# A change to a kernel

A Trainium2 kernel in raw Bass. Each change is traced through the code before it is run; then its result is given, and at the end why.

## The inputs

From the reference program:

~~~python
D_MODEL = 1024
BATCH = 1
SEQ = 1024
DEPTH = 2
CHUNK = 64
Q_BLOCK = 128
HEAD_DIM = 64
EPS = 1e-5
NEG = -1e30
A_HEADS = 4
A_V_DIM = 2 * HEAD_DIM
B_HEADS = 4
B_KV_HEADS = 2
B_GROUP = B_HEADS // B_KV_HEADS
B_WINDOW = 128
B_WIN_CHUNKS = B_WINDOW // CHUNK
C_HEADS = 4
N_ALIBI = A_HEADS + B_HEADS
D_MIX = A_HEADS * A_V_DIM + B_HEADS * HEAD_DIM + C_HEADS * HEAD_DIM
D_FF = 4 * D_MODEL
SPLIT_SIZES = (
    A_HEADS * 2 * HEAD_DIM,
    A_HEADS * 2 * HEAD_DIM,
    A_HEADS * A_V_DIM,
    B_HEADS * HEAD_DIM,
    B_KV_HEADS * HEAD_DIM,
    B_KV_HEADS * HEAD_DIM,
    C_HEADS * HEAD_DIM,
    C_HEADS * HEAD_DIM,
    C_HEADS * HEAD_DIM,
    C_HEADS,
)
D_IN = sum(SPLIT_SIZES)
kernel_name = "hybrid_diff_swa_sink_fox_block"
_drawn_inputs = setup_inputs
def setup_inputs(seed: int = 0) -> dict:
    key = jax.random.key(seed)
    ks = jax.random.split(key, 13)
    nrm = jax.random.normal
    f32 = jnp.float32
    x = nrm(ks[0], (BATCH, SEQ, D_MODEL), f32)
    w_in = nrm(ks[1], (DEPTH, D_MODEL, D_IN), f32) * D_MODEL ** -0.5
    a_lambda = 0.1 * nrm(ks[2], (DEPTH, 4, HEAD_DIM), f32)
    a_subln = 1.0 + 0.02 * nrm(ks[3], (DEPTH, A_V_DIM), f32)
    b_sinks = 0.5 * nrm(ks[4], (DEPTH, B_HEADS), f32)
    c_fbias = 3.0 + 0.5 * nrm(ks[5], (DEPTH, C_HEADS), f32)
    w_out = nrm(ks[6], (DEPTH, D_MIX, D_MODEL), f32) * D_MIX ** -0.5
    g_mix = 1.0 + 0.02 * nrm(ks[7], (DEPTH, D_MODEL), f32)
    g_mlp = 1.0 + 0.02 * nrm(ks[8], (DEPTH, D_MODEL), f32)
    w_up = nrm(ks[9], (DEPTH, D_MODEL, D_FF), f32) * D_MODEL ** -0.5
    w_down = nrm(ks[10], (DEPTH, D_FF, D_MODEL), f32) * D_FF ** -0.5
    g_final = 1.0 + 0.02 * nrm(ks[11], (D_MODEL,), f32)
    return {"x": x, "w_in": w_in, "a_lambda": a_lambda, "a_subln": a_subln, "b_sinks": b_sinks,
            "c_fbias": c_fbias, "w_out": w_out, "g_mix": g_mix, "g_mlp": g_mlp,
            "w_up": w_up, "w_down": w_down, "g_final": g_final}
def setup_inputs(seed=0):
    import zlib
    import numpy as np
    out = dict(_drawn_inputs(seed))
    spreads = {}
    factors = {'a_subln': 4.618, 'b_sinks': 37.517, 'g_final': 23.147, 'c_fbias': 22.976, 'g_mlp': 4.792}
    for name, (base, spread) in spreads.items():
        noise = np.random.default_rng([zlib.crc32(name.encode()), seed]).standard_normal(out[name].shape)
        drawn = base * np.exp(spread * noise) if base else spread * noise
        out[name] = __import__('jax').numpy.asarray(drawn.astype(out[name].dtype))
    for name, factor in factors.items():
        out[name] = (out[name] * factor).astype(out[name].dtype)
    return out
~~~

## The kernel

This version passes the check below. Parts that the changes do not touch are left out, as marked.

~~~python
import math
from contextlib import ExitStack
import numpy as np
import concourse.bass as bass
from concourse import mybir
F32 = mybir.dt.float32
F32R = mybir.dt.float32r
ALU = mybir.AluOpType
ACT = mybir.ActivationFunctionType
AX = mybir.AxisListType
P = 128
BANK = 512
KB = 1024
# ... lines 14 to 22 left out
        self.step, self.first, self.half = step, first, half
        self.values = None
        self.pieces, self.ends, self.ended, self.split = [], None, None, []
# ... lines 26 to 30 left out
        self.second = False
def hybrid_encoder(nc, x, w_in, a_lambda, a_subln, b_sinks, c_fbias, w_out, g_mix, g_mlp,
                   w_up, w_down, g_final, out):
    _, S, D = x.shape
    DEPTH = w_in.shape[0]
    HD = a_lambda.shape[2]
# ... lines 37 to 41 left out
    NC = D // P
# ... lines 43 to 63 left out
    Q, K, V_ = 0, 1, 2
    SLABS = [None, (0, Q), (0, K), (0, V_), (1, Q), (2, K), (2, Q), (2, V_)]
    for p in range(3, PAIRS):
        SLABS += [(p, Q), (p, K), (p, V_)]
    IN = len(SLABS)
# ... lines 69 to 71 left out
    NPARTIAL = 4
    OFIN = [4, 5, 0, 1, 6, 2, 7, 3]
    FINAL_OUT_PS = [0, 1, 3, 0, 1, 3, 0, 1]
    NPLAIN = 2
    NP = (F // P - NPLAIN) // 2
# ... lines 77 to 80 left out
    FFN_LOAD, FFN_DONE, FFN_EVAC = IN + 9, IN + 8, IN + NPARTIAL + 8
# ... lines 82 to 191 left out
    for n, s in enumerate(slots):
        if s.ends is not None and s.ends < IN:
            p, kind = SLABS[s.ends]
# ... lines 195 to 210 left out
    H = S // 2
    PROD = 7
    P1, P5, P6, P2, P7, P3, P4 = range(PROD)
    T1, T2, T3, T4 = range(4)
    C11, C22, C12, C21 = range(4)
# ... lines 216 to 231 left out
    for g in range(STEPS):
# ... lines 233 to 248 left out
        sums += {(P1, P7): 1, (P5, P6): 2, (P3, P2): 1, (P4, P4): 0}[kinds(g)]
    NSUMS, TILE_LOADS = sums, tile_turns
    x_rows = x[0].rearrange("(b p) d -> p b d", p=P)
# ... lines 252 to 258 stand in the diff
        def sem(name):
            return ctx.enter_context(nc.semaphore(name))
        base = (nc.sbuf_base + 31) // 32 * 32
        def place(name, shape, offset, dtype=F32):
            return nc.alloc_sbuf_tensor_at(name, shape, dtype, offset=base + offset)
        W_AT, REGION_AT, PT_AT = 0, (20 * KB, 84 * KB), 148 * KB
        RMS_AT, TMP_AT, GATE_AT, X_AT, T_AT = 156 * KB, 160 * KB, 164 * KB, 168 * KB, 200 * KB
# ... lines 266 to 283 left out
        ring = [place("ring0", [P, S], PT_AT), place("ring1", [P, S], PT_AT + 4 * KB)]
        gate_tmp = place("gate_tmp", [P, S], PT_AT)
        causal_raw = place("causal_raw", [P, P], PT_AT)
        lam_raw = place("lam_raw", [P, DEPTH * 4 * HD], PT_AT + 4 * KB)
        lam_prod_place = place("lam_prod", [P, DEPTH * 2 * HD], PT_AT + 6 * KB)
        sq_sum = place("sq_sum", [P, S], TMP_AT)
        part = place("part", [P, S], TMP_AT)
        xw_hi = place("xw_hi", [P, 2, NPARTIAL, P], RMS_AT, F32R)
        inv_rms = place("inv_rms", [P, S], RMS_AT)
        cum = place("cum", [P, S], GATE_AT)
# ... lines 294 to 300 stand in the diff
        d_hi = [place(f"d_hi{i}", [P, NC, P], at, F32R) for i, at in enumerate(d_at)]
        d_lo = [place(f"d_lo{i}", [P, NC, P], at + 4 * KB, F32R) for i, at in enumerate(d_at)]
        b_hi = [place(f"b_hi{r}", [P, 16, H], REGION_AT[r], F32R) for r in range(2)]
        b_lo = [place(f"b_lo{r}", [P, 16, H], REGION_AT[r] + 32 * KB, F32R) for r in range(2)]
        b_raw = [place(f"b_raw{r}", [P, 16, H], REGION_AT[r] + 32 * KB) for r in range(2)]
        a_hi, a_lo, t_hi, t_lo, t_raw, c_block, c_pair, s_sum, t2_tile = [], [], [], [], [], [], [], [], []
        for l in range(DEPTH):
            z = (DONE * l + FFN_DONE + NPLAIN) % 2
# ... lines 309 to 323 left out
        cursor = [T_AT]
        def small(name, shape, dtype=F32):
            t = place(name, shape, cursor[0], dtype)
            cursor[0] += (4 * int(np.prod(shape[1:])) + 31) // 32 * 32
            assert base + cursor[0] <= nc.sbuf_usable_end
            return t
        ident_raw = place("ident_raw", [P, P], PT_AT + 7 * KB)
# ... lines 331 to 337 stand in the diff
        param = small("param", [P, 64])
        mix_gain = small("mix_gain", [P, DEPTH * NC])
        q_scale = small("q_scale", [P, PAIRS])
# ... lines 341 to 362 left out
        ps = [ctx.enter_context(nc.psum_tensor(f"ps{i}", [P, 2 * BANK], F32)) for i in range(4)]
# ... lines 364 to 424 left out
        a_summed = sem("a_summed")
        a_hi_done = sem("a_hi_done")
        a_split = sem("a_split")
        product = sem("product")
# ... lines 429 to 433 left out
        ring_stored = [sem(f"ring_stored{i}") for i in range(2)]
        c_stored = {b: sem(f"c_stored{b}") for b in (C11, C22, C21)}
        t13_made = sem("t13_made")
        t2_made = sem("t2_made")
        t4_made = sem("t4_made")
        t13_stored = sem("t13_stored")
        t2_stored = sem("t2_stored")
# ... lines 441 to 447 stand in the diff
        b_split = sem("b_split")
        d_loaded = [sem(f"d_loaded{t}") for t in range(4)]
        d_summed = sem("d_summed")
# ... lines 451 to 463 left out
        def pair_bank(n, which):
            if n % 2 == 0:
                return ps[2][:, 0:BANK] if which == "Z" else ps[3][:, 0:BANK] if which == "X" else ps[3][:, BANK:2 * BANK]
# ... lines 467 to 479 stand in the diff
                engine.wait_ge(slab_done, DONE * l + FFN_DONE + NPLAIN)
        def a_source(l, i):
            first, second = slice(0, P), slice(P, 2 * P)
            return {P1: a_raw[:, 0, :, first], P2: a_raw[:, 1, :, first], P4: a_raw[:, 1, :, second],
                    P5: s_sum[l][0][:], P6: s_sum[l][1][:], P7: s_sum[l][2][:], P3: s_sum[l][0][:]}[i]
        def raw_of(g, side):
            name = {P1: "A11", P7: "A21", P5: "A21", P6: "A11", P3: "S2", P2: "A12", P4: "A22b" if side else "A22"}[kinds(g)[side]]
# ... lines 487 to 496 left out
        def _(sp):
# ... lines 498 to 507 left out
            def load(l, n, parts):
                if LOADS * l or not isinstance(n, int) or n:
                    sp.wait_ge(w_split, LOADS * l + n)
                if l and n == 0:
                    sp.wait_ge(d_split, UNITS * l)
                for dst, src in parts:
                    sp.dma_start(dst, src).then_inc(w_loaded, 16)
            def halves_of(src):
                h = NC // 2
                return [(w_raw[:, h:NC], src[:, h:NC]), (w_raw[:, 0:h], src[:, 0:h])]
            for l in range(DEPTH):
                win = w_dram(w_in, l)
                def load_proj(s):
                    if s == 0:
                        return load(l, s, halves_of(win[:, :, D_IN - P:D_IN]))
                    p, kind = SLABS[s]
# ... lines 524 to 560 left out
                up = w_dram(w_up, l).rearrange("p c (m n) -> m p c n", n=P)
                up_pair = w_up[l].rearrange("(h c p) n -> h p c n", p=P, h=2)
                down = w_down[l].rearrange("(g c p) (m n) -> g m p c n", p=P, c=NC, n=P)
                def load_a(n, h):
                    if n == 0:
                        sp.wait_ge(ss_done, 2 * l + 1)
                        sp.wait_ge(last_done, NPARTIAL * (l + 1))
                        if l:
                            sp.wait_ge(a_split, products(l - 1, NP - 1, P4))
                    else:
                        sp.wait_ge(a_split, products(l, n - 1, P6 if h == 0 else P4))
                    at = (NPLAIN + 2 * n) * P
# ... lines 573 to 579 stand in the diff
                    sp.wait_ge(u_squared, (NPLAIN + 4 * NP) * l + NPLAIN + 4 * n + b + 1)
                    sp.dma_start(kept({C11: P1, C22: P3, C21: P2}[b], n), c_block[l][b]).then_inc(c_stored[b], 16)
                both_t = b_saved[0:2].rearrange("i d p n s -> d n p i s")
                far_t = far[:].rearrange("p (i s) -> p i s", i=2)
                def store_t13(n):
                    sp.wait_ge(t13_made, NP * l + n + 1)
                    sp.dma_start(both_t[(n + 1) // 2, (n + 1) % 2], far_t).then_inc(t13_stored, 16)
                def store_t2(n):
                    sp.wait_ge(t2_made, NP * l + n + 1)
                    sp.dma_start(kept(P6, n), t2_tile[l][:]).then_inc(t2_stored, 16)
# ... lines 590 to 611 stand in the diff
                    f, m = g // 4, g % 4
# ... lines 613 to 623 stand in the diff
                        how, at, before = last
                        if how == "sum":
                            sp.wait_ge(d_summed, NSUMS * l + at + 1)
                        else:
                            sp.wait_ge(d_split, UNITS * l + at + 1)
                        if how == "kept":
                            sp.wait_ge(d_kept[before % 4], 16 * (2 * l + (before // 4 >= 3) + 1))
                    group = PHASES[f][1 if name == "A22b" else 0][1]
                    if name == "S2":
                        sp.wait_ge(d_kept[m], 16 * (2 * l + group + 1))
                        src = s_saved[l, group, m]
                    else:
                        half, col = int(name[2]) - 1, (2 * m + int(name[1]) - 1) * P
                        src = down[half, :, NC * group:NC * (group + 1), col:col + P]
                    sp.dma_start(d_raw[t][:], src).then_inc(d_loaded[t], 16)
# ... lines 639 to 643 left out
                def load_b(f, j):
# ... lines 645 to 648 left out
                    if f == 0:
                        sp.wait_ge(product, products(l, NP - 1, (P5, P6, P7, P4)[j // 2]))
                    elif f == 1:
                        sp.wait_ge(product, products(l, NP - 1, P4))
                        if j == 0:
                            sp.wait_ge(c_stored[C11], 16 * NP * (l + 1))
                            sp.wait_ge(t13_made, NP * (l + 1))
                        elif j == 1:
                            sp.wait_ge(c_stored[C22], 16 * NP * (l + 1))
                            sp.wait_ge(t2_made, NP * (l + 1))
                        elif j == 3:
                            sp.wait_ge(t2_stored, 16 * NP * (l + 1))
# ... lines 661 to 663 left out
                    stored = {P1: c_stored[C11], P3: c_stored[C22], P2: c_stored[C21], P5: t13_stored, P7: t13_stored,
                              P6: t2_stored, P4: t4_stored}[i]
# ... lines 666 to 713 stand in the diff
                store_t13(NP - 1)
                load_d(1, "A21")
                store_block(NP - 1, C21)
                store_t2(NP - 1)
                store_t4(NP - 1)
# ... lines 719 to 739 left out
        def _(pool):
# ... lines 741 to 756 left out
            def norm_squares(n):
                for k in range(NC):
# ... lines 759 to 765 left out
                    else:
                        pool.wait_ge(sq_added, NC * n + k)
                        nc.gpsimd.tensor_tensor(sq_sum[:], sq_sum[:], source[:], ALU.add).then_inc(sq_added, 1)
            for l in range(DEPTH):
# ... lines 770 to 792 left out
                nc.gpsimd.tensor_tensor(xw_lo[:].rearrange("p i k n -> p (i k) n"), w_raw[:, 0:2 * NPARTIAL],
                                        xw_hi[:].rearrange("p i k n -> p (i k) n").bitcast(F32),
                                        ALU.subtract).then_inc(w_split, 1)
                low_weights(EXTRA + 1)
                low_weights(EXTRA + 2)
# ... lines 798 to 804 stand in the diff
                norm_squares(2 * l + 1)
        @block.scalar
        def _(act):
            A = nc.scalar
            def split_load(l, n):
                act.wait_ge(w_loaded, 32 * LOADS * l + 32 * n + 32)
                if n == EXTRA:
                    A.activation(xw_hi[:].rearrange("p i k n -> p (i k) n"), w_raw[:, 0:2 * NPARTIAL],
                                 ACT.Copy).then_inc(w_hi_done, 1)
# ... lines 814 to 819 left out
                A.activation(w_hi[:, w_slot(l, d)], w_raw[:], ACT.Copy).then_inc(w_hi_done, 1)
            def prepare(n, k, c, h_hi, gain, square=True):
                A.activation(h_hi[:, c], xt[:, c], ACT.Copy,
                             scale=param[:, bass.ds(gain, 1)]).then_inc(h_hi_done, 1)
                if square:
                    if NC * n + k >= 2:
                        act.wait_ge(sq_added, NC * n + k - 1)
                    A.activation(ring[k % 2][:], xt[:, c], ACT.Square).then_inc(squared, 1)
# ... lines 828 to 832 left out
            def rms_to_rows(n):
                act.wait_ge(rms_spread, n + 1)
                A.activation(inv_rms[:], ps[2][:], ACT.Copy).then_inc(rms_out, 1)
# ... lines 836 to 843 left out
            for c in range(NC):
                act.wait_ge(x_ready, c + 1)
                A.activation(wide_hi[0][:, c], xt[:, c], ACT.Copy, scale=param[:, c:c + 1]).then_inc(h_hi_done, 1)
# ... lines 847 to 852 left out
            act.drain()
            A.activation(rms_col[:], row_sq[:], ACT.Sqrt, bias=eps[:, 0:1], scale=1.0 / D).then_inc(rms_done, 1)
            for l in range(DEPTH):
# ... lines 856 to 858 left out
                def part_high(s):
                    p, kind = SLABS[s]
                    if kind == V_:
                        act.wait_ge(v_turned, NTURNS * l + sum(1 for z in SLABS[1:s + 1] if z[1] == V_))
                        if ORDER[p][0] == "C":
                            A.activation(c_parts[:, kv_slot(p), :, :, 0], ps[1][:].rearrange("p (b m e) -> p b m e", m=2, e=HD),
                                         ACT.Copy).then_inc(part_hi, 1)
                            return
                        A.activation(v_parts[:, kv_slot(p), :, 0], ps[3 if s == 3 else 1][:].rearrange("p (b d) -> p b d", d=P),
                                     ACT.Copy).then_inc(part_hi, 1)
                        return
                    act.wait_ge(evacuated, EVACS * l + s + 1)
                    dst = q_hi[:, q_slot(p)] if kind == Q else k_hi[:, kv_slot(p)]
                    A.activation(dst, part[:], ACT.Copy).then_inc(part_hi, 1)
# ... lines 873 to 880 left out
                act.drain()
                A.activation(g_tmp, g_tmp, ACT.Exp, scale=-1.0)
                act.drain()
# ... lines 884 to 909 left out
                def half_high(half):
                    act.wait_ge(turned, NHALF * l + half.index + 1)
                    bank = bank_of(l, half)
                    src = ps[2][:, BANK * bank:BANK * bank + half.blocks * P]
# ... lines 914 to 920 left out
                    A.activation(pt_hi[:, bank, 0:half.blocks], src.rearrange("p (b q) -> p b q", q=P),
                                 ACT.Copy).then_inc(pt_hi_done, 1)
# ... lines 923 to 941 left out
                for s in slots:
                    if s.ended is not None and s.ended < IN:
                        part_high(s.ended)
                    ahead = s.half and s.half.slab is None and s.step % NQ >= 4
# ... lines 946 to 974 left out
                def t_high(i):
                    act.wait_ge(t_made, 8 * l + 4 + (T1, T3, T2, T4).index(i) + 1)
                    A.activation(t_hi[l][:, i], t_raw[l][:, i], ACT.Copy).then_inc(t_hi_done, 1)
                def square_ring(m):
                    act.wait_ge(evacuated, EVACS * l + FFN_EVAC + m + 1)
                    A.activation(ring[m % 2][:], ring[m % 2][:], ACT.Square).then_inc(u_squared, 1)
                def square_block(n, b):
                    act.wait_ge(c_added, 4 * (NP * l + n) + b + 1)
                    A.activation(c_block[l][b], c_block[l][b], ACT.Square).then_inc(u_squared, 1)
                def copy_out(n, i):
                    b, bank, sign = {P1: (C11, "X", 1.0), P5: (C22, "Z", -1.0), P6: (C12, "X", 1.0)}[i]
                    act.wait_ge(product, products(l, n, i))
                    if NP * l + n:
                        if b != C12:
                            act.wait_ge(c_stored[b], 16 * (NP * l + n))
                        act.wait_ge(t2_made if b == C22 else t13_made, NP * l + n)
                    if n == 0:
                        act.wait_ge(slab_done, DONE * l + FFN_DONE + NPLAIN)
                    A.activation(c_block[l][b], pair_bank(n, bank), ACT.Copy, scale=sign).then_inc(c_copied, 1)
                def a_high(n, i):
                    free_slot(act, l, n, i)
                    if i in (P1, P2, P4):
# ... lines 997 to 1003 stand in the diff
                    t, nth, _ = raw_of(g, side)
                    if u < 3:
                        act.wait_ge(product, products(l, NP - 1, (P6, P4, P7)[u]))
                    else:
                        act.wait_ge(unit_done, UNITS * l + u - 2)
                    if i in (P5, P6, P7, P3):
                        act.wait_ge(d_summed, NSUMS * l + SUMS_AT[g] + (2 if i == P6 else 1))
                    else:
                        act.wait_ge(d_loaded[t], loaded_count(l, t, nth))
                    A.activation(d_hi[u % 3][:], d_raw[t][:], ACT.Copy).then_inc(d_hi_done, 1)
                def b_high(f, j):
                    r = region_of(l, f)
                    act.wait_ge(b_loaded[j], 16 * (NPH * l + f + 1))
                    A.activation(b_hi[r][:, 2 * j:2 * j + 2], b_raw[r][:, 2 * j:2 * j + 2], ACT.Copy).then_inc(b_hi_done, 1)
# ... lines 1018 to 1031 left out
                for c in range(NC // 2):
                    scale_t(c)
                root_mean_square(2 * l)
# ... lines 1035 to 1061 stand in the diff
                    a_high(n + 1, P2)
                    a_high(n + 1, P7)
                    square_block(n, C22)
                    a_high(n + 1, P3)
                    square_block(n, C12)
                    a_high(n + 1, P4)
                    square_block(n, C21)
# ... lines 1069 to 1111 left out
        def _(dve):
# ... lines 1113 to 1124 left out
            V.drain()
# ... lines 1126 to 1134 left out
            V.drain()
            def split_load(l, n):
                dve.wait_ge(w_hi_done, LOADS * l + n + 1)
                j = w_slot(l, load_done(n))
                V.tensor_tensor(w_lo[:, j], w_raw[:], w_hi[:, j].bitcast(F32), ALU.subtract).then_inc(w_split, 1)
            def h_low(count, hi, lo, c, gain):
                dve.wait_ge(h_hi_done, count)
                V.scalar_tensor_tensor(out=lo[:, c], in0=xt[:, c], scalar=param[:, gain:gain + 1],
                                       in1=hi[:, c].bitcast(F32), op0=ALU.mult, op1=ALU.subtract).then_inc(h_split, 1)
# ... lines 1144 to 1157 left out
            V.tensor_reduce(lam_dot[:], lam_prod, AX.X, ALU.add).then_inc(setup_dve, 1)
# ... lines 1159 to 1170 left out
            V.drain()
            for l in range(DEPTH):
# ... lines 1173 to 1175 left out
                def evacuate(s):
# ... lines 1177 to 1179 left out
                    p, kind = SLABS[s]
                    src = ps[s % 2 if s < 4 else 1]
# ... lines 1182 to 1187 left out
                def part_low(s):
                    p, kind = SLABS[s]
# ... lines 1190 to 1287 left out
                def half_low(half):
                    dve.wait_ge(pt_hi_done, NHALF * l + half.index + 1)
                    bank = bank_of(l, half)
                    src = ps[2][:, BANK * bank:BANK * bank + half.blocks * P]
# ... lines 1292 to 1305 left out
                def sum_values(t):
# ... lines 1307 to 1318 left out
                    if grp == "B":
                        dst = o_out[:, 0:2, i * P + HD * n:i * P + HD * n + HD]
                    else:
                        dst = o_out[:, p, i * P:(i + 1) * P].rearrange("p (m e) -> p m e", e=HD)
                    V.tensor_reduce(dst, both, AX.X, ALU.add).then_inc(o_summed, 1)
                def variances(n0, n1):
# ... lines 1325 to 1328 left out
                    V.drain()
                    V.scalar_tensor_tensor(out=o_inv[:, h], in0=o_sq[:, h], scalar=1.0 / P, in1=o_inv[:, h],
                                           op0=ALU.mult, op1=ALU.add).then_inc(o_var, 1)
# ... lines 1332 to 1334 left out
                def add_out(k):
                    dve.wait_ge(x_back[k], 16 * (l + 1))
                    dve.wait_ge(slab_done, DONE * l + OUT + k + 1)
                    V.tensor_tensor(xt[:, k], ps[1][:], xt[:, k], ALU.add).then_inc(evacuated, 1)
# ... lines 1339 to 1379 left out
                V.drain()
# ... lines 1381 to 1387 left out
                for f, c in enumerate(OFIN):
# ... lines 1389 to 1394 left out
                    V.tensor_tensor(xt[:, c], ps[FINAL_OUT_PS[f]][:], xt[:, c], ALU.add).then_inc(evacuated, 1)
# ... lines 1396 to 1401 left out
                def make_t(k):
# ... lines 1403 to 1409 left out
                    V.drain()
# ... lines 1411 to 1418 left out
                    V.drain()
# ... lines 1420 to 1423 left out
                def t_low(i):
                    dve.wait_ge(t_hi_done, 4 * l + i + 1)
                    V.tensor_tensor(t_lo[l][:, i], t_raw[l][:, i], t_hi[l][:, i].bitcast(F32), ALU.subtract).then_inc(t_split, 1)
                def hidden(m):
                    dve.wait_ge(slab_done, DONE * l + FFN_DONE + m + 1)
                    V.scalar_tensor_tensor(out=ring[m][:], in0=ps[m % 2][:], scalar=0.0, in1=inv_rms[:], op0=ALU.max,
                                           op1=ALU.mult).then_inc(evacuated, 1)
                def sum_a(n, k):
                    a11, a12 = a_raw[:, 0, :, 0:P], a_raw[:, 1, :, 0:P]
                    a21, a22 = a_raw[:, 0, :, P:2 * P], a_raw[:, 1, :, P:2 * P]
                    s1, s2, s3 = [t[:] for t in s_sum[l]]
                    out, x, y, op = [(s1, a21, a22, ALU.add), (s2, s1, a11, ALU.subtract), (s3, a11, a21, ALU.subtract),
                                     (s1, s2, a12, ALU.subtract)][k]
                    if k == 0:
                        for h in range(2):
                            dve.wait_ge(a_loaded[h], 16 * (NP * l + n + 1))
                        if n == 0:
                            dve.wait_ge(h_spent, l + 1)
# ... lines 1442 to 1449 stand in the diff
                    dve.wait_ge(product, products(l, n, i))
                    V.tensor_tensor(c_block[l][b], c_block[l][b], pair_bank(n, bank), op).then_inc(c_read, 1)
                def rectify(n, b):
                    rms = inv_rms[:, H * (b in (C12, C22)):H * (b in (C12, C22)) + H]
                    src = c_block[l][b]
                    if b == C21:
                        dve.wait_ge(product, products(l, n, P4))
                        if NP * l + n:
                            dve.wait_ge(t4_stored, 16 * (NP * l + n))
                        src = pair_bank(n, "X")
                    V.scalar_tensor_tensor(out=c_block[l][b], in0=src, scalar=0.0, in1=rms, op0=ALU.max,
                                           op1=ALU.mult).then_inc(c_added, 1)
                far_t = far[:].rearrange("p (i s) -> p i s", i=2)
                def squared_blocks(n, b):
                    return (NPLAIN + 4 * NP) * l + NPLAIN + 4 * n + b + 1
                def make_t13(n):
# ... lines 1466 to 1497 stand in the diff
                        dve.wait_ge(d_loaded[t], loaded_count(l, t, nth))
                        return d_raw[t][:]
                    if kinds(g) == (P1, P7):
                        a11, a21 = have("A11"), have("A21")
                        V.tensor_tensor(a21, a11, a21, ALU.subtract).then_inc(d_summed, 1)
                    elif kinds(g) == (P5, P6):
                        a22, a21 = have("A22"), have("A21")
                        V.tensor_tensor(a21, a21, a22, ALU.add).then_inc(d_summed, 1)
                        a11 = have("A11")
                        V.drain()
                        V.tensor_tensor(a11, a21, a11, ALU.subtract).then_inc(d_summed, 1)
                    elif kinds(g) == (P3, P2):
                        s2, a12 = have("S2"), have("A12")
                        V.tensor_tensor(s2, s2, a12, ALU.subtract).then_inc(d_summed, 1)
                def d_low(u):
                    t, _, _ = raw_of(u // 2, u % 2)
                    dve.wait_ge(d_hi_done, UNITS * l + u + 1)
                    V.tensor_tensor(d_lo[u % 3][:], d_raw[t][:], d_hi[u % 3][:].bitcast(F32), ALU.subtract).then_inc(d_split, 1)
                def b_low(f, j):
                    r, at = region_of(l, f), slice(2 * j, 2 * j + 2)
                    dve.wait_ge(b_hi_done, 8 * NPH * l + 8 * f + j + 1)
                    V.tensor_tensor(b_lo[r][:, at], b_raw[r][:, at], b_hi[r][:, at].bitcast(F32), ALU.subtract).then_inc(b_split, 1)
                def d_add(g, side):
# ... lines 1521 to 1528 left out
                    second = xt[:, 2 * m:2 * m + 2, H:S]
                    V.drain()
# ... lines 1531 to 1553 left out
                V.drain()
                dve.wait_ge(rms_out, 2 * l + 2)
                t_low(T1)
                sum_a(0, 0)
                V.drain()
                sum_a(0, 1)
                a_low(0, P5)
                t_low(T2)
                a_low(0, P6)
# ... lines 1563 to 1620 stand in the diff
                        b_low(0, 2)
                        b_low(0, 3)
                        d_sums(0)
                    add_block(n, C12)
                    V.drain()
                    rectify(n, C12)
                    if ahead:
# ... lines 1628 to 1639 left out
                V.drain()
# ... lines 1641 to 1645 left out
                for g in range(STEPS):
# ... lines 1647 to 1662 left out
                    if m == 1 and l + 1 < DEPTH:
                        dve.wait_ge(far_made, l + 1)
                        V.scalar_tensor_tensor(out=far[:], in0=far[:], scalar=-1.0, in1=far[:], op0=ALU.mult, op1=ALU.min)
                        V.drain()
# ... lines 1667 to 1670 left out
                V.drain()
# ... lines 1672 to 1675 left out
            V.drain()
# ... lines 1677 to 1681 left out
        def _(pe):
# ... lines 1683 to 1715 left out
            for l in range(DEPTH):
# ... lines 1717 to 1806 left out
                def turn_half(half):
# ... lines 1808 to 1810 left out
                    if half.slab is not None:
# ... lines 1812 to 1815 left out
                        src = o_out[:, half.slab]
# ... lines 1817 to 1819 left out
                    for j, b0, n in half.units:
                        if half.slab is None:
                            src = probs[:, (2 * half.step + j) % 4]
# ... lines 1823 to 1932 left out
                def up(m, between=None):
                    pe.wait_ge(w_split, LOADS * l + FFN_LOAD + 1 + m)
                    pe.wait_ge(evacuated, EVACS * l + FFN_EVAC - 1 + m)
                    z = w_slot(l, FFN_DONE + m)
                    for n, c in enumerate(range(NC) if m == NPLAIN - 1 else OFIN):
# ... lines 1938 to 1942 left out
                        if m == NPLAIN - 1 and c == NC // 2 - 1:
                            mm.then_inc(h_spent, 1)
                    mm.then_inc(slab_done, 1)
                def multiply(n, i, bank, h_hi, h_lo, start):
# ... lines 1947 to 1953 stand in the diff
                    mm.then_inc(product, 1)
                def pair(n):
                    done = NP * l + n
                    first, second, lower, upper = slice(0, H), slice(H, S), slice(0, NC // 2), slice(NC // 2, NC)
# ... lines 1958 to 1960 left out
                    if n == 1:
                        pe.wait_ge(evacuated, EVACS * l + FFN_EVAC + NPLAIN)
# ... lines 1963 to 1982 left out
                def unit(g, side):
# ... lines 1984 to 1993 left out
                    for k in range(4):
                        if m == 0:
                            pe.wait_ge(b_split, 8 * NPH * l + 8 * f + 4 * side + k + 1)
                        for j in range(2):
                            at, c = 8 * side + 2 * k + j, 2 * four[k] + j
                            w0, w1, b0, b1 = d_hi[z][:, c], d_lo[z][:, c], b_hi[r][:, at], b_lo[r][:, at]
                            first = k == 0 and j == 0 and (whole or side == 0)
# ... lines 2001 to 2038 left out
~~~

## The check

Each version is built for the chip and then run in the instruction-level simulator with its race detector on. The run must end, and the outputs must be finite and agree with the reference within bounds. A version can fail by a data race, a semaphore race, a deadlock, NaN or inf, wrong values, a read of memory that it has not written, or a refusal by the build. The simulator fills memory that was never written with NaN and refuses most reads of bytes that still belong to an earlier tile. The race detector takes semaphore waits and drains, with what follows from them, as order. Queue order serves between TensorE's matmuls and transposes, except in the row-tile case below; on another engine it does not order a compute instruction's write after an earlier compute instruction's read, whatever the distance. It also counts as data races, when nothing orders them, two engines on one PSUM bank and 32-partition quadrant, reads included; two matmuls from different row tiles of one tiling mode into one bank and quadrant; and two Pool instructions in which different Q7 cores both read or both write the same 16 partitions, the cores being counted from each operand's start partition. A wait on an engine's compute instruction covers its earlier compute instructions. Most reads of SBUF or PSUM bytes last written under another tensor's name are refused, padding included.

## Change 1, to the kernel above

~~~diff
--- before.py
+++ after.py
@@ -252,7 +252,7 @@
     out_rows = out[0].rearrange("(b p) d -> p b d", p=P)
     x_saved = nc.dram_tensor("x_saved", (P, NC, S), F32, kind="Internal").ap()
     cum_saved = nc.dram_tensor("cum_saved", (DEPTH, CH * S), F32, kind="Internal").ap()
-    plain_saved = nc.dram_tensor("plain_saved", (NPLAIN, P, S), F32, kind="Internal").ap()
+    plain_saved = nc.dram_tensor("plain_saved", (P, H), F32, kind="Internal").ap()
     b_saved = nc.dram_tensor("b_saved", (PROD, F // P // 4, P, 2, H), F32, kind="Internal").ap()
     s_saved = nc.dram_tensor("s_saved", (DEPTH, 2, 4, P, NC, P), F32, kind="Internal").ap()
     with ExitStack() as ctx:
@@ -294,7 +294,6 @@
         fold = place("fold", [P, 2 * P], GATE_AT)
         xw_lo = place("xw_lo", [P, 2, NPARTIAL, P], GATE_AT, F32R)
         a_raw = place("a_raw", [P, 2, NC // 2, 2 * P], TMP_AT)
-        v_tile = place("v_tile", [P, 4, H], TMP_AT)
         sq_one = place("sq_one", [P, S], GATE_AT)
         d_raw = [place(f"d_raw{t}", [P, NC, P], at) for t, at in enumerate((W_AT, TMP_AT, GATE_AT, RMS_AT))]
         d_at = [W_AT + 4 * KB, PT_AT, W_AT + 12 * KB]
@@ -331,7 +330,10 @@
         ident_r = small("ident_r", [P, P], F32R)
         ident = ident_r[:].bitcast(F32)
         ones = small("ones", [P, 1])
+        far_at = cursor[0]
         far = small("far", [P, S])
+        far_hi = place("far_hi", [P, NC // 2, P], far_at, F32R)
+        far_lo = place("far_lo", [P, NC // 2, P], far_at + 2 * KB, F32R)
         near = small("near", [P, 2 * P])
         causal = small("causal", [P, P], F32R)
         NPAR = (2 * DEPTH + 1) * NC
@@ -441,7 +443,6 @@
         t4_stored = sem("t4_stored")
         v_loaded = sem("v_loaded")
         v_made = sem("v_made")
-        v_raw_stored = sem("v_raw_stored")
         v_stored = sem("v_stored")
         b_loaded = [sem(f"b_loaded{j}") for j in range(8)]
         b_hi_done = sem("b_hi_done")
@@ -467,13 +468,17 @@
             return ps[1][:, 0:BANK] if which == "Z" else ps[0][:, 0:BANK] if which == "X" else ps[0][:, BANK:2 * BANK]
         def products(l, n, i):
             return PROD * (NP * l + n) + i + 1
+        def a_slot(l, n, i):
+            return (far_hi, far_lo) if (n, i) == (0, P4) else (a_hi[l][i], a_lo[l][i])
         def free_slot(engine, l, n, i):
-            if n:
+            if (n, i) == (0, P4):
+                return
+            if (n, i) == (1, P4):
+                engine.wait_ge(ring_stored[1], 32 * (l + 1))
+            elif n:
                 engine.wait_ge(product, products(l, n - 1, i))
             elif i == P3:
-                engine.wait_ge(ring_stored[0], 16 * (NPLAIN // 2) * (l + 1))
-            elif i == P4:
-                engine.wait_ge(ring_stored[1], 16 * (NPLAIN // 2) * (l + 1))
+                engine.wait_ge(ring_stored[0], 32 * (l + 1))
             elif i in (P1, P2):
                 engine.wait_ge(slab_done, DONE * l + FFN_DONE + NPLAIN - 1)
             elif i in (P6, P7):
@@ -573,7 +578,8 @@
                     sp.dma_start(a_raw[:, h], up_pair[h, :, :, at:at + 2 * P]).then_inc(a_loaded[h], 16)
                 def store_ring(m):
                     sp.wait_ge(u_squared, (NPLAIN + 4 * NP) * l + m + 1)
-                    sp.dma_start(plain_saved[m], ring[m][:]).then_inc(ring_stored[m], 16)
+                    for dst, at in ((kept(P2 if m else P1, -1), 0), (kept(P3, -1) if m else plain_saved, H)):
+                        sp.dma_start(dst, ring[m][:, at:at + H]).then_inc(ring_stored[m], 16)
                 def kept(i, n):
                     return b_saved[KEPT.index(i), (n + 1) // 2, :, (n + 1) % 2]
                 def store_block(n, b):
@@ -590,22 +596,19 @@
                 def store_t4(n):
                     sp.wait_ge(t4_made, NP * l + n + 1)
                     sp.dma_start(kept(P4, n), c_block[l][C21]).then_inc(t4_stored, 16)
-                def load_plain():
-                    sp.wait_ge(a_split, products(l, NP - 1, P4))
+                def load_plain(p, n):
+                    sp.wait_ge(t13_stored, 16 * (NP * l + n))
+                    if 4 * l + p:
+                        sp.wait_ge(v_stored, 16 * (4 * l + p))
                     for m in range(NPLAIN):
-                        sp.wait_ge(ring_stored[m], 16 * (l + 1))
-                        sp.dma_start(v_tile[:, 2 * m:2 * m + 2].rearrange("p h s -> p (h s)"), plain_saved[m]).then_inc(v_loaded, 16)
-                def store_plain():
-                    sp.wait_ge(v_loaded, 32 * (l + 1))
-                    for i, at in ((P1, 0), (P2, 2), (P3, 3)):
-                        sp.dma_start(kept(i, -1), v_tile[:, at]).then_inc(v_raw_stored, 16)
-                def store_plain_t():
-                    sp.wait_ge(v_made, 3 * l + 1)
-                    sp.dma_start(both_t[0, 0], far_t).then_inc(v_stored, 16)
-                    sp.wait_ge(v_made, 3 * l + 2)
-                    sp.dma_start(kept(P6, -1), t2_tile[l][:]).then_inc(v_stored, 16)
-                    sp.wait_ge(v_made, 3 * l + 3)
-                    sp.dma_start(kept(P4, -1), v_tile[:, 2]).then_inc(v_stored, 16)
+                        sp.wait_ge(ring_stored[m], 32 * (l + 1))
+                    first = kept((P1, P3, P3, P2)[p], -1)
+                    second = (plain_saved, plain_saved, kept(P5, -1), kept(P6, -1))[p]
+                    for src, at in ((first, 0), (second, H)):
+                        sp.dma_start(far[:, at:at + H], src).then_inc(v_loaded, 16)
+                def store_plain(p):
+                    sp.wait_ge(v_made, 4 * l + p + 1)
+                    sp.dma_start(kept((P5, P7, P6, P4)[p], -1), far[:, 0:H]).then_inc(v_stored, 16)
                 down = w_down[l].rearrange("(n t p) d -> t p n d", p=P, t=2)
                 def load_d(g, name):
                     t, nth, last = LOAD_OF[g][name]
@@ -613,11 +616,8 @@
                     if last is None:
                         if t == 0:
                             sp.wait_ge(product, products(l, NP - 1, P5))
-                        elif t == 1:
-                            sp.wait_ge(v_raw_stored, 48 * (l + 1))
-                            sp.wait_ge(v_made, 3 * l + 1)
-                        elif t == 2:
-                            sp.wait_ge(v_stored, 48 * (l + 1))
+                        elif t < 3:
+                            sp.wait_ge(a_split, products(l, NP - 1, P4))
                         else:
                             sp.wait_ge(c_added, 4 * NP * (l + 1))
                     else:
@@ -666,48 +666,51 @@
                     sp.wait_ge(stored, 16 * (NP * l + 2 * d + 1))
                     if d == 0:
                         if i in (P1, P2, P3):
-                            sp.wait_ge(v_raw_stored, 48 * (l + 1))
+                            sp.wait_ge(ring_stored[0 if i == P1 else 1], 32 * (l + 1))
                         else:
-                            sp.wait_ge(v_stored, 48 * (l + 1))
+                            sp.wait_ge(v_stored, 64 * (l + 1))
                     at = 2 * j
                     sp.dma_start(b_raw[region_of(l, f)][:, at:at + 2], b_saved[KEPT.index(i), d]).then_inc(b_loaded[j], 16)
                 for m in range(min(3, NPLAIN)):
                     load(l, FFN_LOAD + m, halves_of(up[m]))
                 load_a(0, 0)
                 load_a(0, 1)
-                for m in range(NPLAIN):
-                    store_ring(m)
-                    if m + 3 < NPLAIN:
-                        load(l, FFN_LOAD + m + 3, halves_of(up[m + 3]))
                 load_a(1, 0)
+                store_ring(0)
                 for n in range(NP - 1):
                     load_a(n + 1, 1)
-                    if n:
-                        store_t13(n - 1)
-                        store_block(n - 1, C21)
-                        store_t2(n - 1)
-                        store_t4(n - 1)
+                    if n == 0:
+                        store_ring(1)
+                        store_block(0, C11)
+                        store_block(0, C22)
+                        load_a(2, 0)
+                        continue
+                    store_t13(n - 1)
+                    store_block(n - 1, C21)
+                    store_t2(n - 1)
+                    store_t4(n - 1)
+                    if 2 <= n < 6:
+                        load_plain(n - 2, n)
                     if n + 2 < NP:
                         load_a(n + 2, 0)
+                    if 2 <= n < 6:
+                        store_plain(n - 2)
                     store_block(n, C11)
                     store_block(n, C22)
-                load_plain()
+                load_d(0, "A21")
+                load_d(1, "A11")
                 store_t13(NP - 2)
                 store_block(NP - 2, C21)
                 store_t2(NP - 2)
                 load_b(0, 0)
                 load_d(0, "A11")
                 load_b(0, 1)
-                store_plain()
                 store_t4(NP - 2)
                 load_b(0, 2)
-                store_plain_t()
                 load_b(0, 3)
-                load_d(0, "A21")
                 store_block(NP - 1, C11)
                 load_b(0, 4)
                 load_b(0, 5)
-                load_d(1, "A11")
                 store_block(NP - 1, C22)
                 load_b(0, 6)
                 load_b(0, 7)
@@ -798,7 +801,7 @@
                 norm_squares(2 * l)
                 if l + 1 < DEPTH:
                     pool.wait_ge(t13_stored, 16 * NP * (l + 1))
-                    pool.wait_ge(v_stored, 48 * (l + 1))
+                    pool.wait_ge(v_stored, 64 * (l + 1))
                     pool.wait_ge(t2_made, NP * (l + 1))
                     pool.iota(far[:], [[-1, S]], base=S - P, channel_multiplier=1,
                               allow_small_or_imprecise_dtypes=True).then_inc(far_made, 1)
@@ -997,7 +1000,7 @@
                         act.wait_ge(a_loaded[0 if i == P1 else 1], 16 * (NP * l + n + 1))
                     else:
                         act.wait_ge(a_summed, 4 * (NP * l + n) + (P5, P6, P7, P3).index(i) + 1)
-                    A.activation(a_hi[l][i][:], a_source(l, i), ACT.Copy).then_inc(a_hi_done, 1)
+                    A.activation(a_slot(l, n, i)[0][:], a_source(l, i), ACT.Copy).then_inc(a_hi_done, 1)
                 def d_high(u):
                     g, side = u // 2, u % 2
                     i = kinds(g)[side]
@@ -1035,27 +1038,33 @@
                 a_high(0, P1)
                 t_high(T1)
                 rms_to_rows(2 * l + 1)
+                t_high(T2)
+                t_high(T3)
                 a_high(0, P5)
-                t_high(T2)
                 a_high(0, P6)
                 a_high(0, P2)
                 copy_out(0, P1)
-                t_high(T3)
                 square_ring(0)
                 a_high(0, P7)
                 copy_out(0, P5)
                 t_high(T4)
                 a_high(0, P3)
+                a_high(0, P4)
                 copy_out(0, P6)
                 square_ring(1)
-                a_high(0, P4)
-                for n in range(NP - 1):
-                    if n:
-                        copy_out(n, P1)
+                a_high(1, P1)
+                square_block(0, C11)
+                square_block(0, C22)
+                square_block(0, C12)
+                a_high(1, P5)
+                square_block(0, C21)
+                for i in (P6, P2, P7, P3, P4):
+                    a_high(1, i)
+                for n in range(1, NP - 1):
+                    copy_out(n, P1)
                     a_high(n + 1, P1)
-                    if n:
-                        copy_out(n, P5)
-                        copy_out(n, P6)
+                    copy_out(n, P5)
+                    copy_out(n, P6)
                     a_high(n + 1, P5)
                     a_high(n + 1, P6)
                     square_block(n, C11)
@@ -1442,8 +1451,8 @@
                     V.tensor_tensor(out, x, y, op).then_inc(a_summed, 1)
                 def a_low(n, i):
                     dve.wait_ge(a_hi_done, products(l, n, i))
-                    V.tensor_tensor(a_lo[l][i][:], a_source(l, i), a_hi[l][i][:].bitcast(F32),
-                                    ALU.subtract).then_inc(a_split, 1)
+                    hi, lo = a_slot(l, n, i)
+                    V.tensor_tensor(lo[:], a_source(l, i), hi[:].bitcast(F32), ALU.subtract).then_inc(a_split, 1)
                 def add_block(n, b):
                     i, bank, copies, op = {C11: (P2, "Y", 1, ALU.add), C22: (P7, "X", 2, ALU.add), C12: (P3, "Z", 3, ALU.subtract)}[b]
                     dve.wait_ge(c_copied, 3 * (NP * l + n) + copies)
@@ -1466,32 +1475,25 @@
                     dve.wait_ge(u_squared, squared_blocks(n, C12))
                     if NP * l + n:
                         dve.wait_ge(t13_stored, 16 * (NP * l + n))
-                    if l or n == NP - 1:
-                        dve.wait_ge(v_stored, 48 * (l + (n == NP - 1)))
+                    pieces = 4 * l + min(max(n - 1, 0), 4)
+                    if pieces:
+                        dve.wait_ge(v_stored, 16 * pieces)
+                    if n == 0:
+                        dve.wait_ge(product, products(l, 0, P4))
                     V.tensor_tensor(far_t, c_pair[l], c_block[l][C12].unsqueeze(1).to_broadcast([P, 2, H]),
                                     ALU.subtract).then_inc(t13_made, 1)
                 def make_t2(n):
                     if NP * l + n:
                         dve.wait_ge(t2_stored, 16 * (NP * l + n))
-                    if l or n == NP - 1:
-                        dve.wait_ge(v_stored, 48 * (l + (n == NP - 1)))
                     V.drain()
                     V.tensor_tensor(t2_tile[l][:], c_block[l][C22], far[:, 0:H], ALU.add).then_inc(t2_made, 1)
                 def make_t4(n):
                     dve.wait_ge(u_squared, squared_blocks(n, C21))
                     dve.wait_ge(c_stored[C21], 16 * (NP * l + n + 1))
                     V.tensor_tensor(c_block[l][C21], c_block[l][C21], t2_tile[l][:], ALU.subtract).then_inc(t4_made, 1)
-                def make_plain_t():
-                    dve.wait_ge(v_loaded, 32 * (l + 1))
-                    dve.wait_ge(t13_stored, 16 * (NP * (l + 1) - 1))
-                    V.tensor_tensor(far_t[:, 0], v_tile[:, 0], v_tile[:, 1], ALU.subtract)
-                    V.tensor_tensor(far_t[:, 1], v_tile[:, 3], v_tile[:, 1], ALU.subtract).then_inc(v_made, 1)
-                    dve.wait_ge(t2_stored, 16 * (NP * (l + 1) - 1))
-                    V.drain()
-                    V.tensor_tensor(t2_tile[l][:], v_tile[:, 3], far_t[:, 0], ALU.add).then_inc(v_made, 1)
-                    dve.wait_ge(v_raw_stored, 48 * (l + 1))
-                    V.drain()
-                    V.tensor_tensor(v_tile[:, 2], v_tile[:, 2], t2_tile[l][:], ALU.subtract).then_inc(v_made, 1)
+                def make_plain_t(p):
+                    dve.wait_ge(v_loaded, 32 * (4 * l + p + 1))
+                    V.tensor_tensor(far_t[:, 0], far_t[:, 0], far_t[:, 1], ALU.add if p == 2 else ALU.subtract).then_inc(v_made, 1)
                 def d_sums(g):
                     def have(name):
                         t, nth, _ = LOAD_OF[g][name]
@@ -1563,58 +1565,67 @@
                 a_low(0, P2)
                 hidden(0)
                 sum_a(0, 2)
+                t_low(T3)
+                a_low(0, P7)
                 V.drain()
                 sum_a(0, 3)
-                t_low(T3)
-                a_low(0, P7)
-                hidden(1)
                 a_low(0, P3)
                 t_low(T4)
+                add_block(0, C11)
+                add_block(0, C22)
                 a_low(0, P4)
-                for n in range(NP):
+                hidden(1)
+                a_low(1, P1)
+                V.drain()
+                rectify(0, C11)
+                rectify(0, C22)
+                add_block(0, C12)
+                V.drain()
+                rectify(0, C12)
+                sum_a(1, 0)
+                V.drain()
+                sum_a(1, 1)
+                a_low(1, P5)
+                rectify(0, C21)
+                make_t13(0)
+                make_t2(0)
+                sum_a(1, 2)
+                V.drain()
+                sum_a(1, 3)
+                for i in (P6, P2, P7, P3, P4):
+                    a_low(1, i)
+                for n in range(1, NP):
                     ahead = n + 1 < NP
-                    if n:
+                    if n > 1:
                         make_t13(n - 1)
                         make_t2(n - 1)
-                    if ahead and n:
+                    if ahead:
                         a_low(n + 1, P1)
                         sum_a(n + 1, 0)
                         V.drain()
                         sum_a(n + 1, 1)
                         a_low(n + 1, P5)
-                    if n:
-                        V.drain()
-                        make_t4(n - 1)
-                    if not ahead:
-                        make_plain_t()
+                    V.drain()
+                    make_t4(n - 1)
                     add_block(n, C11)
-                    if ahead and n:
+                    if ahead:
                         sum_a(n + 1, 2)
                     V.drain()
-                    if ahead and n:
+                    if ahead:
                         sum_a(n + 1, 3)
                     rectify(n, C11)
-                    if ahead and n:
+                    if 2 <= n < 6:
+                        make_plain_t(n - 2)
+                    if ahead:
                         a_low(n + 1, P6)
                         a_low(n + 1, P2)
-                    elif not ahead:
+                    else:
                         d_low(0)
                         b_low(0, 0)
                         b_low(0, 1)
                     add_block(n, C22)
                     V.drain()
                     rectify(n, C22)
-                    if ahead and n == 0:
-                        a_low(n + 1, P1)
-                        sum_a(n + 1, 0)
-                        V.drain()
-                        sum_a(n + 1, 1)
-                        a_low(n + 1, P5)
-                        sum_a(n + 1, 2)
-                        V.drain()
-                        sum_a(n + 1, 3)
-                        a_low(n + 1, P6)
-                        a_low(n + 1, P2)
                     if ahead:
                         a_low(n + 1, P7)
                     else:
@@ -1947,7 +1958,7 @@
                     pe.wait_ge(a_split, products(l, n, i))
                     out = pair_bank(n, bank)
                     for c in range(NC // 2):
-                        w0, w1 = a_hi[l][i][:, c], a_lo[l][i][:, c]
+                        w0, w1 = [t[:, c] for t in a_slot(l, n, i)]
                         for k, (w, h) in enumerate(((w0, h_hi), (w0, h_lo), (w1, h_hi))):
                             mm = T.matmul(out, w, h[:, c], start=(start and c == 0 and k == 0),
                                           stop=(c == NC // 2 - 1 and k == 2), skip_group_check=not start)
~~~

### Trace

1. Hunks in order.
 - `plain_saved` becomes (P, H).
 - `v_tile` goes.
 - `far_hi`/`far_lo` (2 KiB each) are placed over `far` (4 KiB).
 - Semaphore `v_raw_stored` goes.
 - `a_slot` sends (0, P4) to the overlay. `free_slot` skips (0, P4) and makes (1, P4) wait on `ring_stored[1]`, now counted in 32s.
 - `store_ring` makes two half DMAs.
 - `load_plain`/`store_plain` become four pieces through `far`.
 - `load_d` and `load_b` waits change.
 - SP order: `load_a(1, 0)` now precedes `store_ring(0)`; `store_ring(1)`, `load_plain` and `store_plain` move into the loop.
 - Pool's iota waits `v_stored` 64(l+1).
 - ACT order in the prologue changes.
 - DVE: `a_low` uses `a_slot`, `make_t13` and `make_t2` waits change, `make_plain_t(p)` is one operation, and the prologue for n = 0 is unrolled.
 - PE reads its weights through `a_slot`.

2. Plain pieces: are the algebra and addresses kept? Ring 0 holds v0, v1 and ring 1 holds v2, v3. The stores put v0 in P1, v1 in `plain_saved`, v2 in P2 and v3 in P3, as before. The pieces give p=0: v0-v1 to P5; p=1: v3-v1 to P7; p=2: v3+P5 to P6; p=3: v2-P6 to P4. These equal the four old results. `KEPT` is not printed; `b_saved[0:2]` pairs P5 and P7 with `far_t` in the old code, and the new names agree with the formulas. Closed.

3. Piece counts. NP = (32-2)/2 = 15. At SP trip n=2 (l=0), `load_plain(0, 2)` waits `t13_stored` 32, and `store_t13(1)` was issued just above. `store_t2(1)` waited `t2_made` 2, so the DVE read of `far[:, 0:H]` is over. Two DMAs bring `v_loaded` to 32, which `make_plain_t(0)` awaits. `make_t13(2)` has pieces = 1 and waits `v_stored` 16. At n=5, p=3: `v_loaded` 128, then `make_t13(5)` waits `v_stored` 64. At l=1, n=0, pieces = 4, so 64. Every shared count is awaited at its full issued total. Closed.

4. Does the piece order deadlock? On SP, `load_plain` stands before `load_a(n + 2, 0)`, which needs `a_low(n+1, P6)`. DVE runs `make_plain_t` before that `a_low`, and it needs only `load_plain`. `store_plain` follows and finds `v_made`. No cycle.

5. The overlay. `a_high(0, P4)` writes `far_hi`, `a_low(0, P4)` writes `far_lo`, and PE reads both under those names. `make_t13(0)` waits `product` for (0, P4) before it writes `far`. The earlier attention reads of `far` come before `slab_done`, which the P1 copy awaits. `make_t2` reads `far` written by `make_t13`, after a drain. The names hold.

6. Order of splits. P1,P5,P6,P2,P7,P3,P4 are indices 0 to 6. ACT and DVE both keep this order for n=0 and n=1, so `products` counts match.

7. `s_sum` reuse in the prologue. `sum_a(0, 3)` overwrites s1 after `a_low(0, P5)` and a drain. `sum_a(1, 0)` overwrites s1 after `a_low(0, P3)`, with drains between. Closed.

8. The moved `load_a(1, 0)`: does its wait cover all readers of `a_raw[:, 0]`? The wait is `sp.wait_ge(a_split, products(l, n - 1, P6 if h == 0 else P4))`. For l=0, n=1, h=0 that is products(0, 0, P6) = 0+2+1 = 3. It is met when `a_low(0, P6)` completes. The DMA then writes `a_raw[:, 0]`.

9. DVE readers of half 0 for n=0: `a_low(0, P1)` reads a11, `sum_a(0, 0)` reads a21, `sum_a(0, 1)` reads a11, and `sum_a(0, 2)` computes `(s3, a11, a21, ALU.subtract)`, reading both quarters of `a_raw[:, 0]`. The printed order is `a_low(0, P6)`, `a_low(0, P2)`, `hidden(0)`, `sum_a(0, 2)`. The last reader therefore comes after the instruction that raises `a_split` to 3.

10. Did another wait cover this before? The old SP order ran `store_ring(0)` and `store_ring(1)` before `load_a(1, 0)`. `store_ring(1)` waits `u_squared` 2, from `square_ring(1)`, which waits for `hidden(1)`'s `evacuated`. The old DVE order put `hidden(1)` after `sum_a(0, 2)` and `sum_a(0, 3)`. That chain ordered the read before the DMA.

11. What orders it now? SP issues `load_a(0, 0)`, `load_a(0, 1)`, `load_a(1, 0)` with nothing between. `load_a(0, *)` waits only on `ss_done` and `last_done`, which precede n=0's sums. `store_ring(0)` now comes after the DMA, and even it would lead only to `hidden(0)`, which stands before `sum_a(0, 2)`. Nothing SP awaits covers the DVE read.

12. Do later trips share this? For n ≥ 1, `sum_a(n + 1, 2)` stands before `a_low(n + 1, P6)`, and in the new n=1 prologue `sum_a(1, 2)` precedes the loop containing P6. Their `a_split` P6 waits cover the sum. Only n=0 is exposed, once per layer.

13. Can the timing hide it? `hidden(0)` waits for `slab_done` of the first up slab and lies between the trigger and the read. The DMA can start as soon as `a_split` reaches 3. In any case the two accesses, a DMA write and a DVE read of the same SBUF bytes, have no semaphore path between them, and a detector working from waits reports that.

14. Remaining places. `load_d` for t=1 waits the last P4 split, the last reader of `a_raw` at TMP_AT. t=2 waits the same count; its GATE_AT neighbours are only partly printed. `load_b` d=0 waits 32(l+1) or 64(l+1), matching the stores.

15. Forecast: the plain-slab pieces, the overlay on `far` and the counts all close. The fault met first is in layer 0: `load_a(1, 0)` overwrites `a_raw[:, 0]` with no order against `sum_a(0, 2)`, on every schedule. The finding is a data race; wrong values would be its secondary effect.

Verdict before the run: it fails with a data race (chance of passing: 4 in 100).

### Result

The version failed with a data race.

~~~text
RaceCondition: Single-core race (core 0)
WRITE(a_raw_89) without proper synchronization with prior op READ(a_raw_89) which is DVE instruction #1077, but this WRITE is only synchronized with DVE instructions through #1074. The current op is SDMA packets on HWDGE queue of SP (qSPDynamicHW) engines 0,1,2,3,4,5,6,7,8,9,10,11,12,13,14,15 (#89 on engine 0).
Prior Instruction I-7856 : DVE TensorTensor out=[dt.float32@s_sum0_2_127_set:[[512, 128], [1, 512]]] in=[dt.float32@a_raw_89_set:[[2048, 128], [256, 4], [1, 128]], dt.float32@a_raw_89_set+128:[[2048, 128], [256, 4], [1, 128]]] op=AluOpType.subtract  update:S[a_summed]++1
Current Instruction I-326 :  SP DMACopy wait:S[a_split]>=3 out=[dt.float32@a_raw_89_set:[[2048, 128], [256, 4], [1, 256]]] in=[dt.float32@in_w_up_dram_set+512:[[4096, 128], [524288, 4], [1, 256]]] queue=qSPDynamicHW mode=Copy oob_is_err=True cce_op=AluOpType.bypass single_packet=False ant_dge_precooked=True  update:S[a_loaded0]+=16
~~~

## Trying a fix

Steps 9 and 11 found it: DVE #1077 is `sum_a(0, 2)`, reading `a_raw[:, 0]` into `s_sum`; SP's DMA #89 is `load_a(1, 0)`, ordered only through DVE #1074 by `a_split` 3. `load_a` must await the third `a_summed` of its previous trip; half 1 is already covered.

~~~diff
--- before.py
+++ after.py
@@ -575,4 +575,6 @@
                     else:
                         sp.wait_ge(a_split, products(l, n - 1, P6 if h == 0 else P4))
+                        if h == 0:
+                            sp.wait_ge(a_summed, 4 * (NP * l + n - 1) + 3)
                     at = (NPLAIN + 2 * n) * P
                     sp.dma_start(a_raw[:, h], up_pair[h, :, :, at:at + 2 * P]).then_inc(a_loaded[h], 16)
~~~

The count is 3 for layer 0, n = 1, reached exactly by `sum_a(0, 2)`; four sums per trip keep it right later. DVE reaches that sum after `hidden(0)`, which needs no later SP entry, and `store_ring(0)` still precedes nothing it waits for, so no cycle appears. From n = 2 on the wait is implied. The risk is a hidden second fault in the reordered prologue, the `far` overlay or the early `load_d` calls, whose surroundings are partly unprinted. Chance of passing: 80 in 100.

The patched version passed the check.

The patched version passes in the simulator and was not run on a chip. The wait cures the fault: `load_a(1, 0)` now waits for `sum_a(0, 2)`, and so past `hidden(0)`. In "SP's DMA #89" the number is that of the packets on engine 0; the instruction is I-326. "`store_ring(0)` still precedes nothing it waits for" is unclear: it now queues behind the wait, but its waiter `a_high(0, P3)` comes after that sum anyway.

## Why change 1 failed

The deciding rule is the check's: a wait on an engine's compute instruction covers that instruction and its earlier compute instructions, not the later ones. Before the change SP order lent the rest: `store_ring(1)` stood ahead of `load_a(1, 0)`, and its wait led back to `hidden(1)`, behind the sum.

A chip is exposed too. The Trainium skill's architecture page calls unsynchronised concurrent access to one memory a real hazard.

The trace in hindsight. Steps 8 to 11 decided it, and the finding holds.

Step 11 is false in "`load_a(0, *)` waits only on `ss_done` and `last_done`": for l = 1 it also waits `a_split` at `products(l - 1, NP - 1, P4)`, which is 105. That is the previous layer's count, so the finding stands.

Step 2 rested on the left-out `KEPT`, step 5 on left-out attention lines, and step 14 on partly printed neighbours. The patched version keeps all three places and passes, which settles them for the check, not for a chip.

To carry over. When a reload is moved ahead of other work on its issuing queue, list every reader of the buffer and check that each compute instruction among them is covered by the reload's own wait or by a wait or an explicit drain still ahead of it on that queue, because the moved-past stores may have carried that order.
